# A change to a kernel

A Trainium2 kernel in raw Bass. Each change is traced through the code before it is run; then its result is given, and at the end why.

## The inputs

From the reference program:

~~~python
D_MODEL = 2048
BATCH = 1
SEQ = 1024
DEPTH = 1
CHUNK = 64
EPS = 1e-6
NEG_INF = -1e30
A_HEADS = 6
A_DK = 128
A_DV = 128
A_QF = A_HEADS * A_DK
A_WIDTH = A_HEADS * A_DV
B_HEADS = 5
B_DH = 128
B_WIDTH = B_HEADS * B_DH
B_PREV_CHUNKS = 8
B_BAND = B_PREV_CHUNKS + 1
REL_CLIP = 128
C_HEADS = 5
C_DK = 64
C_DV = 128
C_QK = C_HEADS * C_DK
C_WIDTH = C_HEADS * C_DV
ROPE_BASE = 10000.0
D_MIX = A_WIDTH + B_WIDTH + C_WIDTH
SPLIT_SIZES = (A_QF, A_QF, A_WIDTH, A_WIDTH,
               B_WIDTH, B_WIDTH, B_WIDTH, B_WIDTH,
               C_QK, C_QK, C_WIDTH, C_WIDTH)
D_IN = 2 * A_QF + 2 * A_WIDTH + 4 * B_WIDTH + 2 * C_QK + 2 * C_WIDTH
kernel_name = "hybrid_hgrn2_bandattn_retention"
_drawn_inputs = setup_inputs
def setup_inputs(seed: int = 0) -> dict:
    key = jax.random.key(seed)
    ks = jax.random.split(key, 8)
    x = jax.random.normal(ks[0], (BATCH, SEQ, D_MODEL), jnp.float32)
    w_in = jax.random.normal(ks[1], (DEPTH, D_MODEL, D_IN), jnp.float32) * D_MODEL ** -0.5
    norm_gain = 1.0 + 0.05 * jax.random.normal(ks[2], (DEPTH, D_MODEL), jnp.float32)
    lb_logits = 0.5 * jax.random.normal(ks[3], (DEPTH, A_QF), jnp.float32)
    hgrn_norm_gain = 1.0 + 0.05 * jax.random.normal(ks[4], (DEPTH, A_DV), jnp.float32)
    rel_bias = 0.1 * jax.random.normal(ks[5], (DEPTH, B_HEADS, 2 * REL_CLIP + 1), jnp.float32)
    w_out = jax.random.normal(ks[6], (DEPTH, D_MIX, D_MODEL), jnp.float32) * D_MIX ** -0.5
    final_gain = 1.0 + 0.05 * jax.random.normal(ks[7], (D_MODEL,), jnp.float32)
    return {"x": x, "w_in": w_in, "norm_gain": norm_gain, "lb_logits": lb_logits,
            "hgrn_norm_gain": hgrn_norm_gain, "rel_bias": rel_bias, "w_out": w_out,
            "final_gain": final_gain}
def setup_inputs(seed=0):
    import zlib
    import numpy as np
    out = dict(_drawn_inputs(seed))
    spreads = {}
    factors = {'hgrn_norm_gain': 3.414, 'rel_bias': 29.628}
    for name, (base, spread) in spreads.items():
        noise = np.random.default_rng([zlib.crc32(name.encode()), seed]).standard_normal(out[name].shape)
        drawn = base * np.exp(spread * noise) if base else spread * noise
        out[name] = __import__('jax').numpy.asarray(drawn.astype(out[name].dtype))
    for name, factor in factors.items():
        out[name] = (out[name] * factor).astype(out[name].dtype)
    return out
~~~

## The kernel

This version passes the check below. Parts that the changes do not touch are left out, as marked.

~~~python
from contextlib import ExitStack
import numpy as np
import concourse.bass as bass
from concourse import mybir
F32 = mybir.dt.float32
F32R = mybir.dt.float32r
I8 = mybir.dt.int8
ALU = mybir.AluOpType
ACT = mybir.ActivationFunctionType
AX_X = mybir.AxisListType.X
P = 128
D_MODEL, SEQ = 2048, 1024
# ... lines 13 to 15 left out
BLK = SEQ // P
HALF = 512
# ... lines 18 to 20 left out
A_HEADS, A_DK = 6, 128
# ... lines 22 to 59 left out
YSLOTS = 4
LEVELS = [64, 32, 16, 8, 4, 2, 1]
NL = len(LEVELS)
NM = NL - 1
# ... lines 64 to 70 stand in the diff
M0_C, M1_C = M0_B + B_HEADS * B_M0, M1_B + B_HEADS * B_M1
PARTS_C = A_HEADS * A_PARTS
M0_O = M0_C + C_HEADS * C_M0
def shape_tables():
# ... lines 75 to 80 left out
    start = np.ones((P, HALF), np.float32)
    start[:, ::P] = 0
    half = C_DK // 2
    freq = np.float32(10000.0) ** (-np.linspace(0.0, 1.0, half, dtype=np.float32))
    ang = np.arange(SEQ, dtype=np.float32)[:, None] * freq[None, :].astype(np.float32)
# ... lines 86 to 97 left out
def build(nc, xT, wi, w, wo, gain, lbl, hgain, relb, fgain, ident_d, level_d, start_d, rot_d, dec_d, outT):
    y_dram = nc.dram_tensor("y_scratch", (UNITS, P, SEQ), F32, kind="Internal").ap()
    z_dram = nc.dram_tensor("z_scratch", (TO, P, SEQ), F32, kind="Internal").ap()
    rel_dram = nc.dram_tensor("rel_scratch", (B_HEADS, BAND + P), F32, kind="Internal").ap()
    with ExitStack() as ctx:
        def sb(name, shape, dt=F32):
            return ctx.enter_context(nc.sbuf_tensor(name, shape, dt))
        def sem(name):
            return ctx.enter_context(nc.semaphore(name))
# ... lines 107 to 110 left out
        row = 4 * SEQ
        at = next_at()
        mv_hi = sb("mv_hi", [P, KB, SEQ], F32R)
        mv_lo = sb("mv_lo", [P, KB, SEQ], F32R)
        raws = over("raws", [P, RAWS, HALF], at + HK * row)
        sum_sq = [over(f"sum_sq{n}", [P, HALF], at + (HK + RAWS // 2) * row + n * row // 2) for n in range(2)]
        y_in = over("y_in", [P, YSLOTS, SEQ], at + (KB + HK) * row)
        acc_in = over("acc_in", [P, 2 * KB, SEQ], at)
# ... lines 119 to 123 left out
        arena = sb("arena", [P, 16, SEQ])
        in_hi = [over(f"in_hi{t}", [P, HK, HALF], arena_at + 8 * t * row, F32R) for t in range(2)]
        in_lo = [over(f"in_lo{t}", [P, HK, HALF], arena_at + (8 * t + 4) * row, F32R) for t in range(2)]
        x_first = over("x_first", [P, HK, HALF], arena_at + 8 * row)
        sq_first = over("sq_first", [P, HK, HALF], arena_at + 12 * row)
        rstd_at = next_at()
        rstd = sb("rstd", [P, SEQ])
# ... lines 131 to 133 left out
        part_hi = sb("part_hi", [P, HALF], F32R)
        part_lo = sb("part_lo", [P, HALF], F32R)
        stage = sb("stage", [P, SEQ])
        x_even = over("x_even", [P, SEQ], part_at)
        x_entry = [x_even, stage]
        in_raws = [over(f"in_raw{m}", [P, HALF], (at + 15 * row, at + 31 * row, rstd_at)[m // 2] + m % 2 * row // 2)
# ... lines 140 to 153 left out
        arena_r = over("arena_r", [P, 16, SEQ], arena_at, F32R)
        def arr(n):
            return arena[:, n, :]
        ones_f32 = stage[:, 0:P]
        def blocks(n):
            return arena[:, n, :].rearrange("p (c t) -> p c t", c=BLK)
        T2, GATE, VT, V, Y, ST, KDT, QE = range(8)
        K, LV1, LV0, B, T3, T1, Q, SC = range(8, 16)
# ... lines 162 to 173 left out
        def half(n):
            return slice(n * HALF, n * HALF + HALF)
# ... lines 176 to 195 left out
        prj = [ctx.enter_context(nc.psum_tensor(f"prj{n}", [P, SEQ], F32)) for n in range(2)]
        mix = [ctx.enter_context(nc.psum_tensor(f"mix{n}", [P, SEQ], F32)) for n in range(2)]
        def bank(s):
            return prj[(s // 2) % 2][:, half(s % 2)]
        def mixb(n):
            return mix[n][:, :].rearrange("p (c t) -> p c t", c=BLK)
# ... lines 202 to 232 left out
        filled = [sem("mix0_filled"), sem("mix1_filled")]
# ... lines 234 to 242 left out
        rstd_ready = sem("rstd_ready")
# ... lines 244 to 247 left out
        silu_sig = sem("silu_sig")
        silu_done = sem("silu_done")
# ... lines 250 to 258 left out
        k_ready = sem("k_ready")
# ... lines 260 to 264 left out
        lv_exp = sem("lv_exp")
        lv_ready = sem("lv_ready")
# ... lines 267 to 270 left out
        kd_ready = sem("kd_ready")
        end_ready = sem("end_ready")
        state_ready = sem("state_ready")
# ... lines 274 to 280 stand in the diff
        y_stored = sem("y_stored")
        bias_in = sem("bias_in")
        bias_ready = sem("bias_ready")
# ... lines 284 to 410 left out
        def _(sp):
# ... lines 412 to 450 left out
            def store_tile(g):
                sp.wait_ge(tile_evicted, g - IN_TILES + 1)
                sp.dma_start(z_dram[g], stage[:]).then_inc(z_stored, 16)
# ... lines 454 to 541 left out
            sp.wait_ge(filled[1], M1_C + C_M1 * C_HEADS)
# ... lines 543 to 584 left out
        def _(pool):
# ... lines 586 to 588 left out
            nc.gpsimd.tensor_tensor(ones[:], ones_f32, ones_f32, ALU.mult).then_inc(ones_ready, 1)
# ... lines 590 to 605 left out
            for n in range(IN_GRANULES, W0 + 2 * OPEN):
                q, done = wslot(n), n - IN_GRANULES
                pool.wait_ge(w_in[q], 16 * (done // NG + 1))
                nc.gpsimd.tensor_scalar(w_hi[q][:], w_sum[q][:], 1.0, None, ALU.mult).then_inc(w_hi_done, 1)
# ... lines 610 to 620 left out
        def _(pe):
# ... lines 622 to 636 left out
            def project(g, stages):
# ... lines 638 to 642 left out
                for k in range(KB):
# ... lines 644 to 648 left out
                    for wt, mv in ((w_hi, mv_hi), (w_hi, mv_lo), (w_lo, mv_hi)):
                        for side in range(2):
                            last = nc.tensor.matmul(
                                prj[pair][:, half(side)], wt[wslot(q)][:, kk, :], mv[:, k, half(side)],
# ... lines 653 to 658 left out
            def fill(n, before):
                if not (isinstance(before, int) and before == 0):
                    pe.wait_ge(drained[n], before)
            def transposes(n, src, wait, value, before):
                pe.wait_ge(const_in, 112)
                pe.wait_ge(wait, value)
                fill(n, before)
                for c in range(BLK):
                    last = nc.tensor.transpose(mixb(n)[:, c, :], blocks(src)[:, c, :], ident[:])
                last.then_inc(filled[n], 1)
            def a_vtr(u):
                return transposes(0, VT, z2_in, 16 * (u + 1), A_M0 * u + 4)
            def part_sums(out, use):
# ... lines 672 to 689 stand in the diff
                    m = n % 2
                    pe.wait_ge(lv_ready, 2 * (NM * u + n + 1))
                    fill(m, (A_M0 * u + n // 2) if m == 0 else (A_M1 * u + 1 + n // 2))
                    size = LEVELS[n]
                    for c in range(BLK):
                        if n < WIDE:
                            for early in range(0, P, 2 * size):
                                late = early + size
                                out_row = early + size * (c % 2)
                                last = nc.tensor.matmul(
                                    mixb(m)[out_row:out_row + size, c, late:late + size],
                                    blocks(LV[n % 2])[:, c, early:early + size],
                                    blocks(LV[n % 2])[:, c, late:late + size], start=True, stop=True)
                        else:
                            for at in range(0, P, ROWS):
                                part = blocks(LV[n % 2])[:, c, at:at + ROWS]
                                last = nc.tensor.matmul(mixb(m)[at:at + ROWS, c, at:at + ROWS], part, part,
                                                        start=True, stop=True)
                    last.then_inc(filled[m], 1)
                return stage
            def a_kdtr(u):
                def stage():
                    transposes(1, T3, kd_ready, u + 1, A_M1 * u + 4)
                    a_vtr(u)
                return stage
            def a_state(u):
                def stage():
                    pe.wait_ge(drained[1], A_M1 * u + 5)
                    pe.wait_ge(drained[0], A_M0 * u + 5)
                    for c in range(BLK - 1):
                        last = nc.tensor.matmul(mixb(1)[:, c, :], blocks(KDT)[:, c, :],
                                                blocks(V)[:, c, :], start=True, stop=True)
                    last.then_inc(filled[1], 1)
                return stage
            def a_out(u):
                def stage():
                    pe.wait_ge(drained[1], A_M1 * u + 6)
                    pe.wait_ge(qe_ready, u + 1)
                    fill(0, A_M0 * u + 5)
                    for c in range(BLK):
                        last = nc.tensor.matmul(mixb(0)[:, c, :], blocks(V)[:, c, :],
                                                blocks(SC)[:, c, :], start=True, stop=(c == 0))
                        if c > 0:
                            last = nc.tensor.matmul(mixb(0)[:, c, :], blocks(ST)[:, c, :],
                                                    blocks(QE)[:, c, :], start=False, stop=True)
                    last.then_inc(filled[0], 1)
                return stage
            def sum_squares(n, use, half, before):
                def stage():
                    cols = slice(half * HALF, half * HALF + HALF)
                    if half == 0:
                        fill(n, before)
                    last = part_sums(mix[n][:, cols], use + half)
# ... lines 743 to 749 stand in the diff
                nk = max(2, min(p + 1, B_BAND))
                first, out_at = max(p, nk - 1) + 1 - nk, score_at(p)
                cuts = [0, nk * P] if nk < B_BAND else [0, 3 * P, nk * P]
                for lo, hi in zip(cuts, cuts[1:]):
                    keys = slice(first * P + lo, first * P + hi)
                    for wt, mv in ((BQH, BKH), (BQH, BK), (BQ, BKH)):
                        last = nc.tensor.matmul(
                            mix[0][:, out_at + lo:out_at + hi], arena_r[:, wt, p * P:p * P + P],
                            arena_r[:, mv, keys], start=(wt == BQH and mv == BKH), stop=(wt == BQ))
                last.then_inc(filled[0], 1)
            def b_ptr(i, p):
                pe.wait_ge(p_ready, BLK * i + p + 1)
                fill(1, M1_B + B_M1 * i + 2 * p)
                nk = min(p + 1, B_BAND)
                for j in range(nk):
                    last = nc.tensor.transpose(mixb(1)[:, j, :], blocks(BP[p % 2])[:, j, :], ident[:])
                last.then_inc(filled[1], 1)
            def b_pv(i, p):
                fill(1, M1_B + B_M1 * i + 2 * p + 1)
                nk = min(p + 1, B_BAND)
                for j in range(nk):
                    last = nc.tensor.matmul(mixb(1)[:, 5, :], blocks(V)[:, p + 1 - nk + j, :],
                                            blocks(BT[p % 2])[:, j, :], start=(j == 0),
                                            stop=(j == nk - 1))
                last.then_inc(filled[1], 1)
            def b_visit(i, n):
                def stage():
                    if n >= 2:
                        b_pv(i, n - 2)
                    if n < BLK:
                        b_scores(i, n)
                    if 1 <= n <= BLK:
                        b_ptr(i, n - 1)
                return stage
# ... lines 784 to 789 left out
            def c_scores(i):
                def stage():
                    pe.wait_ge(c_k, i + 1)
                    pe.wait_ge(c_rot, i + 1)
                    fill(1, M1_C + C_M1 * i + 1)
                    for c in range(BLK):
                        last = nc.tensor.matmul(mixb(1)[:, c, :], blocks(CK)[:, c, :],
                                                blocks(CQK)[:, c, :], start=True, stop=True)
                    last.then_inc(filled[1], 1)
                return stage
            def c_state(i):
                def stage():
                    pe.wait_ge(drained[1], M1_C + C_M1 * i + 1)
                    fill(0, M0_C + C_M0 * i + 1)
                    kt = arena[:, CKT, 0:BLK * C_DK].rearrange("p (c k) -> p c k", c=BLK)
                    for c in range(BLK - 1):
                        last = nc.tensor.matmul(mixb(0)[0:C_DK, c, :], kt[:, c, :],
                                                blocks(V)[:, c, :], start=True, stop=True)
                    last.then_inc(filled[0], 1)
                return stage
            def c_out(i):
                def stage():
                    pe.wait_ge(drained[0], M0_C + C_M0 * i + 2)
                    pe.wait_ge(c_qd, i + 1)
                    fill(1, M1_C + C_M1 * i + 2)
                    for c in range(BLK):
                        last = nc.tensor.matmul(mixb(1)[:, c, :], blocks(V)[:, c, :],
                                                blocks(CSC)[:, c, :], start=True, stop=(c == 0))
                        if c > 0:
                            last = nc.tensor.matmul(mixb(1)[:, c, :], blocks(CST)[:, c, :],
                                                    blocks(CQD)[:, c, :], start=False, stop=True)
                    last.then_inc(filled[1], 1)
                return stage
            def c_ss(i, half):
                return sum_squares(0, PARTS_C + 2 * i, half, M0_C + C_M0 * i + 2)
            def ones_product(n):
# ... lines 826 to 836 stand in the diff
            for st in range(OPEN, IN_STEPS):
                pe.wait_ge(in_acc_done, st - 3)
                for q in range(2):
# ... lines 840 to 845 left out
            def put(slot, *parts):
                before = stages[slot]
                def stage():
                    before()
                    for part in parts:
                        part()
# ... lines 852 to 859 stand in the diff
                put(b + 13, a_level(u, 4))
                put(b + 15, a_level(u, 5))
                put(b + 16, a_near(u))
                put(b + 17, a_kdtr(u))
                put(b + 18, a_state(u))
                put(b + 20, a_out(u))
                put(b + 22, a_ss(u, 0))
                put(b + 24 if u < A_HEADS - 1 else b + 23, a_ss(u, 1))
            for i in range(B_HEADS):
                b = B_FROM + B_EACH * i
                put(b, b_vtr(i))
                for n in range(BLK + 2):
                    put(b + 1 + n, b_visit(i, n))
            for i in range(C_HEADS - 1):
                b = C_AT[i]
                put(b, c_ktr(i), c_vtr(i))
                put(b + 1, c_scores(i))
                put(b + 2, c_state(i))
                put(b + 4, c_out(i))
                put(b + 5, c_ss(i, 0))
                put(b + 6, c_ss(i, 1))
            last_c = C_HEADS - 1
            for slot_at, part in ((223, c_ktr), (224, c_scores), (225, c_vtr), (227, c_state), (229, c_out)):
                put(slot_at, part(last_c))
            put(231, c_ss(last_c, 0))
# ... lines 885 to 910 left out
            def output_ss(n):
                pe.wait_ge(fsq_added, last_square[n] + 1)
                nc.tensor.matmul(mix[0][:, half(n)], ones[:].bitcast(F32), sum_sq[n][:], start=True,
# ... lines 914 to 922 left out
        def _(act):
# ... lines 924 to 934 left out
            def sigmoid_exp(m, at=T2):
                act.wait_ge(silu_clamped, m + 1)
                exp(arr(at), arr(at), scale=-1.0).then_inc(silu_exp, 1)
            def sigmoid_ln(m, at=T2):
                act.wait_ge(silu_exp, m + 1)
                ln(arr(at), arr(at), bias=1.0).then_inc(silu_log, 1)
            def sigmoid_inv(m, at=T2):
                act.wait_ge(silu_log, m + 1)
                exp(arr(at), arr(at), scale=-1.0).then_inc(silu_sig, 1)
# ... lines 944 to 947 left out
            def copy_v(fills):
                act.wait_ge(filled[0], fills)
                nc.scalar.activation(arr(V), mix[0][:], ACT.Copy).then_inc(drained[0], 1)
            def part_high(src):
                nc.scalar.activation(part_hi[:], src, ACT.Copy).then_inc(parts_hi, 1)
# ... lines 953 to 1010 left out
            def in_rms(n, nth):
                act.wait_ge(ss_ready, nth)
                inv_rms(mix[1][:, half(n)], mix[1][:, half(n)], D_MODEL, (rms_log, 1, nth)
                        ).then_inc(rstd_ready, 1)
# ... lines 1015 to 1025 left out
            def evict_until(slot):
                while pe_slot["next"] < DIRECT and 2 * NG * (pe_slot["next"] - IN_TILES + 1) <= slot:
# ... lines 1028 to 1032 left out
                    nc.scalar.activation(stage[:], prj[std_pair(g)][:], ACT.Copy).then_inc(tile_evicted, 1)
# ... lines 1034 to 1040 left out
            def a_z_second(u):
# ... lines 1042 to 1045 left out
                exp(arr(K), arr(T3), scale=-1.0).then_inc(z_sig, 1)
# ... lines 1047 to 1049 left out
            def qe_exp_of(u):
                act.wait_ge(b_ready, 2 * u + 2)
                exp(arr(QE), arr(B)).then_inc(qe_exp, 1)
                exp(end_dec[:, :], blocks(B)[:, :, P - 1]).then_inc(end_ready, 1)
# ... lines 1054 to 1070 left out
            for v in range(IN_STEPS):
# ... lines 1072 to 1082 left out
                if v == 6 * IN_PAIRS + 4:
                    act.wait_ge(w_used, 2 * 6 * IN_PAIRS)
                    load_z(0, K, z0_in)
# ... lines 1086 to 1096 left out
                    a_z_second(0)
                if v == 6 * IN_PAIRS + 9:
                    sigmoid(0, Q)
                if v == 6 * IN_PAIRS + 13:
# ... lines 1101 to 1108 stand in the diff
            load_z(2, VT, z2_in)
            qe_exp_of(0)
            h_high(13)
            def a_unit(u):
                b = A_FROM + A_EACH * u
                if u > 0:
                    a_z_first(u)
                    a_z_second(u)
                    sigmoid(2 * u, Q)
                    norm_first(0, A_M0 * u, 2 * u, u - 1)
# ... lines 1119 to 1136 stand in the diff
                evict_until(b + 6)
                for n in range(2, NM):
                    lv_exp_of(u, n)
                    evict_until(b + (8, 9, 11, 12)[n - 2])
# ... lines 1141 to 1144 left out
                exp(arr(LV0)[:, 0:HALF], arr(LV0)[:, 0:HALF]).then_inc(near_exp, 1)
                act.wait_ge(near_prod, 2 * u + 2)
                act.wait_ge(filled[1], A_M1 * u + 1)
                part_high(arr(LV0)[:, 0:HALF])
                load_z(4 * u + 4, K if u < A_HEADS - 1 else BQ, z0_in)
                if u == A_HEADS - 1:
                    load_z(TB + 1, BK, z3_in)
                act.wait_ge(silu_done, 2 * u + 2)
                load_z(4 * u + 5 if u < A_HEADS - 1 else TB + 3, T1, z1_in)
                evict_until(b + 13)
                act.wait_ge(filled[1], A_M1 * u + 5)
                nc.scalar.activation(arr(KDT), mix[1][:], ACT.Copy).then_inc(drained[1], 1)
                copy_v(A_M0 * u + 5)
                evict_until(b + 17)
                load_z(4 * u + 6, VT, z2_in)
            def norm_first(n_o, o_fills, gate, m):
                act.wait_ge(silu_done, gate)
                act.wait_ge(filled[n_o], o_fills)
                nc.scalar.activation(arr(T2), mix[n_o][:], ACT.Square).then_inc(osq_ready, 1)
                act.wait_ge(osq_ready, m + 1)
                part_high(arr(T2)[:, 0:HALF])
            def norm_second(first_used):
                act.wait_ge(first_part_used, first_used)
                part_high(arr(T2)[:, HALF:SEQ])
            def norm_ln(n_ss, ss_fills, stored):
                act.wait_ge(filled[n_ss], ss_fills)
                act.wait_ge(y_stored, stored)
                act.wait_ge(ones_ready, 2)
                ln(arr(Y), mix[n_ss][:], scale=1.0 / P, bias=eps_sb[:, 0:1]).then_inc(drained[n_ss], 1)
# ... lines 1174 to 1179 left out
                    nc.scalar.activation(arena_r[:, dst, :], arr(src), ACT.Copy).then_inc(bq_high, 1)
            for u in range(A_HEADS):
                a_unit(u)
# ... lines 1183 to 1189 stand in the diff
            def b_unit(i):
                if i > 0:
                    store_y(B0 + i - 1)
# ... lines 1193 to 1199 left out
                for n in range(BLK + 2):
# ... lines 1201 to 1216 left out
                    if 1 <= n <= BLK:
                        width = min(n, B_BAND) * P
                        act.wait_ge(filled[1], M1_B + B_M1 * i + 2 * n - 1)
                        nc.scalar.activation(arr(BT[(n - 1) % 2])[:, 0:width], mix[1][:, 0:width],
# ... lines 1221 to 1229 left out
                act.wait_ge(silu_done, 2 * A_HEADS + i + 1)
# ... lines 1231 to 1246 left out
            def c_unit(i):
# ... lines 1248 to 1253 left out
                else:
                    sigmoid(m)
                    act.wait_ge(filled[1], M1_C + C_M1 * i + 2)
# ... lines 1257 to 1266 left out
                norm_first(1, M1_C + C_M1 * i + 3, m + 1, A_HEADS + i)
                if not late:
                    scaled_k(i + 1)
# ... lines 1270 to 1276 stand in the diff
                if late:
                    store_y(UNITS - 2)
                    partner(i + 1)
# ... lines 1280 to 1293 left out
            act.wait_ge(filled[1], M1_C)
# ... lines 1295 to 1306 left out
            load_y(3)
            for n in range(4):
                first_hi(n)
# ... lines 1310 to 1316 stand in the diff
            norm_ln(0, M0_C + C_M0 * i + 3, 16 * UNITS)
            norm_exp(0, M0_C + C_M0 * i + 3)
            store_y(UNITS - 1)
            first_hi(HK - 1)
            def comb_high(idx):
                act.wait_ge(comb_sum, HK + idx + 1)
                if len(y_terms(idx)) == 2:
                    src = mix[0][:, half(idx % 2)]
# ... lines 1325 to 1341 left out
            def final_rms(n, done):
                act.wait_ge(fss_ready, done + 1)
                inv_rms(mix[0][:, half(n)], mix[0][:, half(n)], D_MODEL,
# ... lines 1345 to 1359 left out
        def _(dve):
# ... lines 1361 to 1365 left out
            def evict(g, dst):
                dve.wait_ge(w_used, std_used(g))
                return tt(arr(dst), prj[std_pair(g)][:], rstd[:], ALU.mult)
            def landed(t, dst, arrived, count):
# ... lines 1370 to 1372 left out
                return tt(arr(dst), arr(dst), rstd[:], ALU.mult)
            def silu_clamp(m, at=T2):
                ts(arr(at), arr(T1), -SAFE, None, ALU.max).then_inc(silu_clamped, 1)
# ... lines 1376 to 1379 left out
            def silu_finish(m, dst, scale, at=T2):
                dve.wait_ge(silu_sig, m + 1)
                stt(out=arr(dst), in0=arr(T1), scalar=scale, in1=arr(at), op0=ALU.mult,
                    op1=ALU.mult).then_inc(silu_done, 1)
            def states(m, n, rows, st, fills, decay):
                dve.wait_ge(filled[n], fills)
                for c in range(BLK - 1):
                    cur = blocks(st)[0:rows, c + 1, :]
                    inc = mixb(n)[0:rows, c, :]
                    if c == 0:
                        new = nc.vector.tensor_copy(cur, inc)
                    else:
                        dve.wait_ge(state_ready, (BLK - 2) * m + c)
                        new = stt(out=cur, in0=blocks(st)[0:rows, c, :], scalar=decay(c), in1=inc,
                                  op0=ALU.mult, op1=ALU.add)
# ... lines 1395 to 1398 left out
            def first_lo_of(i):
                dve.wait_ge(in_comb_hi, i + 1)
                stt(out=in_lo[0][:, i, :], in0=x_first[:, i, :], scalar=gain_sb[:, i:i + 1],
                    in1=in_hi[0][:, i, :].bitcast(F32), op0=ALU.mult, op1=ALU.subtract).then_inc(in_comb_lo, 1)
# ... lines 1403 to 1415 left out
            def in_comb_low(idx):
# ... lines 1417 to 1419 left out
                if len(in_terms(idx)) == 2:
                    new = tt(out, mix[0][:, half(e)], hi, ALU.subtract)
                else:
                    k = HK * in_terms(idx)[0][0] + idx % HK
                    new = stt(out=out, in0=x_entry[e][:, half(0)], scalar=gain_sb[:, k:k + 1], in1=hi,
                              op0=ALU.mult, op1=ALU.subtract)
                new.then_inc(in_comb_lo, 1)
            def in_add_square(q):
# ... lines 1428 to 1435 left out
                if q in (0, HK):
                    new = nc.vector.tensor_copy(mix[1][:, half(n)], square)
                elif q == sum_done[n]:
                    new = tt(square, mix[1][:, half(n)], square, ALU.add)
                else:
                    new = tt(mix[1][:, half(n)], mix[1][:, half(n)], square, ALU.add)
                new.then_inc(in_sq_added, 1)
            def in_accumulate(st):
# ... lines 1444 to 1447 left out
                for c, sign in IN_PRODUCTS[j][4]:
                    out = in_acc(p, c)
                    if j < 2:
                        last = (nc.vector.tensor_copy(out, bank(st)) if sign > 0
                                else ts(out, bank(st), -1.0, None, ALU.mult))
# ... lines 1453 to 1455 left out
            def in_scale(k):
                v, p, c = spills[k]
                dve.wait_ge(rstd_ready, 2)
                dve.wait_ge(in_acc_done, v + 1)
                out = in_acc(p, c)
                by = rstd[:, half(c[1])] if v == IN_STEPS - 1 else mix[1][:, half(c[1])]
                if v == IN_STEPS - 1:
                    dve.wait_ge(rstd_ready, 3)
                tt(out, out, by, ALU.mult).then_inc(in_scaled, 1)
            def h_low(s):
                k = H_ROWS[s]
                dve.wait_ge(h_hi, s + 1)
                stt(out=mv_lo[:, k, :], in0=x_row(k), scalar=gain_sb[:, k:k + 1],
                    in1=mv_hi[:, k, :].bitcast(F32), op0=ALU.mult, op1=ALU.subtract).then_inc(h_lo, 1)
# ... lines 1470 to 1478 left out
            def bounds():
# ... lines 1480 to 1482 left out
                tt(lb_all[:, 2, :], lb_all[:, 0, :], lb_all[:, 1, :], ALU.mult).then_inc(start_dve, 1)
# ... lines 1484 to 1486 left out
                ts(lb_all[:, 1, :], lb_all[:, 0, :], -1.0, 1.0, ALU.mult, ALU.add).then_inc(start_dve, 1)
# ... lines 1488 to 1490 left out
            def lv_diff_of(u, n):
                size = LEVELS[n]
                if n >= 2:
                    m = n % 2
                    dve.wait_ge(filled[m], (A_M0 * u + n // 2) if m == 0 else (A_M1 * u + 1 + n // 2))
                b, lv = lv_view(B, size), lv_view(LV[n % 2], size)
                ref = b[:, :, 0, size - 1:size].to_broadcast([P, SEQ // (2 * size), size])
                tt(lv[:, :, 1, :], b[:, :, 1, :], ref, ALU.subtract).then_inc(lv_diff, 1)
                tt(lv[:, :, 0, :], ref, b[:, :, 0, :], ALU.subtract).then_inc(lv_diff, 1)
            def lv_mult(u, n):
                size = LEVELS[n]
                lv = lv_view(LV[n % 2], size)
                dve.wait_ge(lv_exp, NM * u + n + 1)
                tt(lv[:, :, 1, :], lv[:, :, 1, :], lv_view(Q, size)[:, :, 1, :],
                   ALU.mult).then_inc(lv_ready, 1)
                tt(lv[:, :, 0, :], lv[:, :, 0, :], lv_view(K, size)[:, :, 0, :],
                   ALU.mult).then_inc(lv_ready, 1)
            def near_diff_of(u):
                dve.wait_ge(filled[0], A_M0 * u + 3)
                b = lv_view(B, 1)
                tt(arr(LV0)[:, 0:HALF], b[:, :, 1, 0], b[:, :, 0, 0], ALU.subtract).then_inc(near_diff, 1)
            def near_mult(u):
                dve.wait_ge(near_exp, u + 1)
                near = arr(LV0)[:, 0:HALF]
                tt(near, near, lv_view(Q, 1)[:, :, 1, 0], ALU.mult).then_inc(near_prod, 1)
                dve.wait_ge(near_prod, 2 * u + 1)
                tt(near, near, lv_view(K, 1)[:, :, 0, 0], ALU.mult).then_inc(near_prod, 1)
            def part_low(src, use):
                dve.wait_ge(parts_hi, use + 1)
                tt(part_lo[:], src, part_hi[:].bitcast(F32), ALU.subtract).then_inc(parts_split, 1)
            def near_drain(u):
                dve.wait_ge(filled[0], A_M0 * u + 4)
                dve.wait_ge(drained[1], A_M1 * u + 4)
                nc.vector.memset(wait_pad[:], 0.0)
                odd = blocks(SC).rearrange("p c (t two) -> p c t two", two=2)[:, :, :, 1]
                mask = level[:, NM - WIDE:NM - WIDE + 1, 1::2].to_broadcast([P, BLK, P // 2])
                nc.vector.copy_predicated(odd, mask, mix[0][:, 0:HALF].rearrange(
                    "p (c t) -> p c t", c=BLK)).then_inc(drained[0], 1)
            def lv_drain(u, n):
                m, size = n % 2, LEVELS[n]
                dve.wait_ge(filled[m], (A_M0 * u + 1 + n // 2) if m == 0 else (A_M1 * u + 2 + n // 2))
                dve.wait_ge(drained[1 - m], (A_M1 * u + 1 + n // 2) if m == 0 else (A_M0 * u + 1 + n // 2))
                if n < WIDE:
                    for early in range(0, P, 2 * size):
                        late = early + size
                        for odd in range(2):
                            row = early + size * odd
                            last = nc.vector.tensor_copy(blocks(SC)[early:early + size, odd::2, late:late + size],
                                                         mixb(m)[row:row + size, odd::2, late:late + size])
# ... lines 1540 to 1543 left out
                nc.vector.copy_predicated(blocks(SC), mask, mixb(m)).then_inc(drained[m], 1)
            def a_head(u):
                nc.vector.tensor_copy(lb_now[:], lb_all[:, :, u:u + 1]).then_inc(lb_copied, 1)
                dve.wait_ge(z0_in, 16 * (u + 1))
                ts(arr(LV1), arr(K), -SAFE, None, ALU.max).then_inc(z_clamped, 1)
                dve.wait_ge(z_clamped, u + 1)
                ts(arr(LV0), arr(K), SAFE, 0.0, ALU.add, ALU.min).then_inc(z_under, 1)
                dve.wait_ge(z1_in, 16 * (2 * u + 1))
                silu_clamp(2 * u, Q)
            def a_logf(u):
# ... lines 1554 to 1556 left out
                stt(out=arr(LV0), in0=arr(LV0), scalar=lb_now[:, 2, :], in1=arr(B), op0=ALU.mult,
# ... lines 1558 to 1560 left out
                tt(arr(LV0), arr(LV0), arr(T3), ALU.subtract).then_inc(logf_ready, 1)
            def a_key(u):
                dve.wait_ge(z_sig, u + 1)
                stt(out=arr(K), in0=arr(LV1), scalar=lb_now[:, 1, :], in1=arr(K), op0=ALU.mult,
                    op1=ALU.mult).then_inc(k_ready, 1)
            def a_scan(u):
                dve.wait_ge(logf_ready, u + 1)
                for half in range(2):
                    cols = slice(half * HALF, half * HALF + HALF)
                    nc.vector.tensor_tensor_scan(arr(B)[:, cols], scan_mask[:], arr(LV0)[:, cols], 0.0,
                                                 ALU.mult, ALU.add).then_inc(b_ready, 1)
            def kd_diff_of(u):
                dve.wait_ge(b_ready, 2 * u + 2)
# ... lines 1574 to 1585 stand in the diff
            def qe_mult(u):
                dve.wait_ge(qe_exp, u + 1)
                tt(arr(QE), arr(QE), arr(Q), ALU.mult).then_inc(qe_ready, 1)
            def a_unit(u):
                if u > 0:
                    a_logf(u)
                    a_key(u)
                    a_scan(u)
# ... lines 1594 to 1613 stand in the diff
                    if n + 2 < NM:
                        lv_diff_of(u, n + 2)
                    if n == 4:
                        near_diff_of(u)
# ... lines 1618 to 1623 left out
                        dve.wait_ge(z1_in, 16 * (2 * u + 2))
                        silu_clamp(2 * u + 1)
                    if n + 2 < NM:
                        lv_mult(u, n + 2)
# ... lines 1628 to 1634 stand in the diff
                dve.wait_ge(end_ready, u + 1)
                states(u, 1, P, ST, A_M1 * u + 6, lambda c: end_dec[:, c:c + 1])
            def a_finish_out(u):
                scale_y(u, u, 2 * u + 2, 0, A_M0 * u + 6, hgain_sb[:, 0:1])
            def rms_y(u, m, n, scale):
                dve.wait_ge(orms_ready, m + 1)
                stt(out=arr(Y), in0=mix[n][:], scalar=scale, in1=arr(Y), op0=ALU.mult,
                    op1=ALU.mult).then_inc(drained[n], 1)
            def gate_y(gate, n, o_drain):
                dve.wait_ge(drained[n], o_drain)
                dve.wait_ge(silu_done, gate)
                tt(arr(Y), arr(Y), arr(GATE), ALU.mult).then_inc(y_ready, 1)
# ... lines 1647 to 1661 left out
            for v in range(IN_STEPS):
# ... lines 1663 to 1674 left out
                    bounds()
                if 1 <= v < OPEN:
                    for q in range(3 * v - 3, min(3 * v, HK)):
                        in_add_square(q)
# ... lines 1679 to 1685 stand in the diff
                    if sp_of[0] == v:
                        in_scale(k)
                if v in h_at:
                    h_low(h_at[v])
# ... lines 1690 to 1696 left out
                if v == 6 * IN_PAIRS + 11:
                    a_scan(0)
                if v == 6 * IN_PAIRS + 12:
# ... lines 1700 to 1706 stand in the diff
            for u in range(A_HEADS):
                a_unit(u)
            def b_block(i, p):
                nk = min(p + 1, B_BAND)
                w, m = nk * P, p % 2
                dve.wait_ge(filled[0], M0_B + B_M0 * i + 2 + p)
                if p >= 2:
                    dve.wait_ge(filled[1], M1_B + B_M1 * i + 2 * p - 3)
                stt(out=arr(BP[m])[:, 0:w], in0=mix[0][:, score_at(p):score_at(p) + w], scalar=B_DH ** -0.5,
                    in1=bias[:, 0:w][:, ::-1], op0=ALU.mult, op1=ALU.add).then_inc(drained[0], 1)
# ... lines 1717 to 1722 left out
                ts(arr(BP[m])[:, 0:w], arr(BP[m])[:, 0:w], row_inv[:, m, :], None,
                   ALU.mult).then_inc(p_ready, 1)
            def b_out(i, p):
                if p == 0:
                    dve.wait_ge(y_stored, 16 * (B0 + i) + 16)
                dve.wait_ge(filled[1], M1_B + B_M1 * i + 2 * p + 2)
                nc.vector.tensor_copy(blocks(Y)[:, p, :], mixb(1)[:, 5, :]).then_inc(drained[1], 1)
# ... lines 1730 to 1740 left out
            def b_unit(i):
# ... lines 1742 to 1763 left out
                dve.wait_ge(silu_done, 2 * A_HEADS + i + 1)
                dve.wait_ge(drained[1], M1_B + B_M1 * (i + 1))
                tt(arr(Y), arr(Y), arr(GATE), ALU.mult).then_inc(y_ready, 1)
            landed(TB + 2, VT, z2_in, A_HEADS + 1).then_inc(v_ready, 1)
            b_qk(0)
            part_low(arr(T2)[:, 0:HALF], PARTS_C - 2)
            b_low(0)
            part_low(arr(T2)[:, HALF:SEQ], PARTS_C - 1)
# ... lines 1772 to 1786 left out
            def rotate(i):
                dve.wait_ge(c_partner, 4 * i + 4)
                tt(arr(T3), arr(T3), arr(CSIN), ALU.mult).then_inc(c_sin, 1)
                tt(arr(CQK), arr(CQK), arr(CCOS), ALU.mult).then_inc(c_cos, 1)
# ... lines 1791 to 1793 left out
            def q_decay(i):
                dve.wait_ge(c_rot, i + 1)
                dve.wait_ge(cdec_in, 16 * i + 16)
                if i > 0:
                    dve.wait_ge(filled[1], M1_C + C_M1 * i)
                tt(blocks(CQD), blocks(CQK), dec[:, None, P:2 * P].to_broadcast([P, BLK, P]),
                   ALU.mult).then_inc(c_qd, 1)
            def key_decay(i):
                dve.wait_ge(filled[1], M1_C + C_M1 * i + 1)
                ts(arena[:, CKT, 0:BLK * C_DK].rearrange("p (c k) -> p c k", c=BLK),
                   mixb(1)[:, :, C_DK:P], dec[:, 2 * P:2 * P + 1], C_DK ** -0.5, ALU.mult,
                   ALU.mult).then_inc(drained[1], 1)
            def score_decay(i):
                dve.wait_ge(filled[1], M1_C + C_M1 * i + 2)
                tt(blocks(CSC), mixb(1), dec[:, None, 0:P].to_broadcast([P, BLK, P]),
                   ALU.mult).then_inc(drained[1], 1)
# ... lines 1810 to 1918 left out
            def scale_half(n, first, end):
                dve.wait_ge(fin_rstd, 2 - n)
                for t in range(first, end):
                    out = acc(t // 2, (t % 2, n))
                    stt(out=out, in0=out, scalar=fgain_sb[:, t:t + 1], in1=mix[0][:, half(n)],
                        op0=ALU.mult, op1=ALU.mult).then_inc(out_ready, 1)
# ... lines 1925 to 1939 left out
def layouts(x, w_in, norm_gain, lb_logits, hgrn_norm_gain, rel_bias, w_out, final_gain):
    sizes = [A_HEADS * A_DK] * 4 + [B_HEADS * B_DH] * 4 + [C_HEADS * C_DK] * 2 + [C_HEADS * P] * 2
    at = np.concatenate([[0], np.cumsum(sizes)])
# ... lines 1943 to 1976 left out
~~~

## The check

Each version is built for the chip and then run in the instruction-level simulator with its race detector on. The run must end, and the outputs must be finite and agree with the reference within bounds. A version can fail by a data race, a semaphore race, a deadlock, NaN or inf, wrong values, a read of memory that it has not written, or a refusal by the build. The simulator fills memory that was never written with NaN and refuses most reads of bytes that still belong to an earlier tile.

## Change 1, to the kernel above

~~~diff
--- before.py
+++ after.py
@@ -64,7 +64,7 @@
 WIDE = 2
 ROWS = 32
 A_M0, A_M1 = 6, 7
-A_PARTS = 5
+A_PARTS = 3
 B_M0, B_M1 = 1 + BLK, 2 * BLK
 C_M0, C_M1 = 3, 3
 M0_B, M1_B = A_HEADS * A_M0, A_HEADS * A_M1
@@ -274,7 +274,6 @@
         parts_hi = sem("parts_hi")
         parts_split = sem("parts_split")
         first_part_used = sem("first_part_used")
-        diag_prod = sem("diag_prod")
         osq_ready = sem("osq_ready")
         orms_ready = sem("orms_ready")
         y_ready = sem("y_ready")
@@ -672,18 +671,23 @@
                 pe.wait_ge(parts_split, use + 1)
                 nc.tensor.matmul(out, ones[:], part_hi[:], start=True, stop=False)
                 return nc.tensor.matmul(out, ones[:], part_lo[:], start=False, stop=True)
-            def a_diag(u, side):
+            def a_diag(u):
                 def stage():
-                    if side == 0:
-                        pe.wait_ge(rstd_ready, 3)
-                        fill(1, A_M1 * u)
-                    last = part_sums(mix[1][:, half(side)], A_PARTS * u + side)
-                    last.then_inc(first_part_used if side == 0 else filled[1], 1)
+                    pe.wait_ge(rstd_ready, 3)
+                    pe.wait_ge(k_ready, u + 1)
+                    pe.wait_ge(silu_done, 2 * u + 1)
+                    fill(1, A_M1 * u)
+                    for c in range(BLK):
+                        for at in range(0, P, ROWS):
+                            last = nc.tensor.matmul(mixb(1)[at:at + ROWS, c, at:at + ROWS],
+                                                    blocks(K)[:, c, at:at + ROWS], blocks(Q)[:, c, at:at + ROWS],
+                                                    start=True, stop=True)
+                    last.then_inc(filled[1], 1)
                 return stage
             def a_near(u):
                 def stage():
                     fill(0, A_M0 * u + 3)
-                    part_sums(mix[0][:, 0:HALF], A_PARTS * u + 2).then_inc(filled[0], 1)
+                    part_sums(mix[0][:, 0:HALF], A_PARTS * u).then_inc(filled[0], 1)
                 return stage
             def a_level(u, n):
                 def stage():
@@ -743,7 +747,7 @@
                     last.then_inc(first_part_used if half == 0 else filled[n], 1)
                 return stage
             def a_ss(u, half):
-                return sum_squares(1, A_PARTS * u + 3, half, A_M1 * u + 6)
+                return sum_squares(1, A_PARTS * u + 1, half, A_M1 * u + 6)
             def b_scores(i, p):
                 pe.wait_ge(bq_low, 2 * i + 2)
                 fill(0, M0_B + B_M0 * i + 1 + p)
@@ -826,11 +830,6 @@
                 pe.wait_ge(in_sq_added, sum_done[n] + 1)
                 nc.tensor.matmul(mix[1][:, half(n)], ones[:].bitcast(F32), stage[:, half(1)], start=True,
                                  stop=True).then_inc(ss_ready, 1)
-            def a_diag_level(u):
-                def stage():
-                    a_diag(u, 1)()
-                    a_level(u, 0)()
-                return stage
             pe.wait_ge(ones_ready, 3)
             for n in range(2 * OPEN):
                 in_product(n, range(GRAN * (n // OPEN), GRAN * (n // OPEN) + GRAN))
@@ -852,8 +851,8 @@
                 stages[slot] = stage
             for u in range(A_HEADS):
                 b = A_FROM + A_EACH * u
-                put(b + 6, a_diag(u, 0))
-                put(b + 8, a_diag_level(u))
+                put(b + 7, a_diag(u))
+                put(b + 8, a_level(u, 0))
                 put(b + 9, a_level(u, 1))
                 put(b + 11, a_level(u, 2))
                 put(b + 12, a_level(u, 3))
@@ -1101,8 +1100,6 @@
                     kd_exp_of(0)
                     lv_exp_of(0, 0)
             act.wait_ge(in_comb_lo, HK + IN_COMBS)
-            act.wait_ge(diag_prod, 1)
-            part_high(arr(SC)[:, 0:HALF])
             lv_exp_of(0, 1)
             h_high(12)
             act.wait_ge(w_used, IN_GRANULES)
@@ -1119,18 +1116,14 @@
                     kd_exp_of(u)
                     qe_exp_of(u)
                     lv_exp_of(u, 0)
-                    norm_second(2 * u)
+                    norm_second(u)
                     norm_ln(1, A_M1 * u, 16 * u)
-                    act.wait_ge(diag_prod, u + 1)
-                    part_high(arr(SC)[:, 0:HALF])
                     norm_exp(1, A_M1 * u)
                     evict_until(b + 4)
                 act.wait_ge(silu_done, 2 * u + 1)
                 load_z(4 * u + 3, T1, z1_in)
                 if u > 0:
                     lv_exp_of(u, 1)
-                act.wait_ge(first_part_used, 2 * u + 1)
-                part_high(arr(SC)[:, HALF:SEQ])
                 if u == 0:
                     h_high(14)
                     h_high(15)
@@ -1183,7 +1176,7 @@
             norm_first(0, M0_B, 2 * A_HEADS, A_HEADS - 1)
             load_bias(0)
             b_high(0)
-            norm_second(2 * A_HEADS)
+            norm_second(A_HEADS)
             norm_ln(1, M1_B, 16 * A_HEADS)
             norm_exp(1, M1_B)
             evict_until(A_FROM + A_EACH * A_HEADS + 4)
@@ -1270,7 +1263,7 @@
                     if i < C_HEADS - 3:
                         act.wait_ge(silu_done, m + 1)
                         load_z(TC + 3 * i + 5, T1, z1_in)
-                norm_second(2 * A_HEADS + i + 1)
+                norm_second(A_HEADS + i + 1)
                 norm_ln(0, M0_C + C_M0 * i + 3, 16 * (C0 + i) + 16)
                 norm_exp(0, M0_C + C_M0 * i + 3)
                 evict_until(b + 6)
@@ -1310,7 +1303,7 @@
             for n in range(4, HK):
                 load_y(n)
             norm_first(1, M1_C + C_M1 * i + 3, m, A_HEADS + i)
-            norm_second(2 * A_HEADS + i + 1)
+            norm_second(A_HEADS + i + 1)
             sigmoid(m, GATE)
             for n in range(4, HK - 1):
                 first_hi(n)
@@ -1574,12 +1567,8 @@
                 dve.wait_ge(k_ready, u + 1)
                 ends = blocks(B)[:, :, P - 1:P].to_broadcast([P, BLK, P])
                 tt(blocks(T3), ends, blocks(B), ALU.subtract).then_inc(kd_diff, 1)
-            def a_diag_prod(u):
+            def a_query(u):
                 silu_finish(2 * u, Q, A_DK ** -0.5, Q)
-                dve.wait_ge(silu_done, 2 * u + 1)
-                if u > 0:
-                    dve.wait_ge(filled[0], A_M0 * u)
-                tt(arr(SC), arr(Q), arr(K), ALU.mult).then_inc(diag_prod, 1)
             def kd_mult(u):
                 dve.wait_ge(kd_exp, u + 1)
                 tt(arr(T3), arr(T3), arr(K), ALU.mult).then_inc(kd_ready, 1)
@@ -1594,20 +1583,20 @@
                     kd_diff_of(u)
                     part_low(arr(T2)[:, 0:HALF], A_PARTS * u - 2)
                     lv_diff_of(u, 0)
-                    a_diag_prod(u)
+                    a_query(u)
                     part_low(arr(T2)[:, HALF:SEQ], A_PARTS * u - 1)
                     lv_diff_of(u, 1)
                     qe_mult(u)
-                    part_low(arr(SC)[:, 0:HALF], A_PARTS * u)
                     kd_mult(u)
                     lv_mult(u, 0)
                     a_finish_out(u - 1)
-                part_low(arr(SC)[:, HALF:SEQ], A_PARTS * u + 1)
                 lv_mult(u, 1)
                 if u == 0:
                     h_low(14)
                     h_low(15)
                 dve.wait_ge(filled[1], A_M1 * u + 1)
+                if u > 0:
+                    dve.wait_ge(filled[0], A_M0 * u)
                 tt(blocks(SC), mixb(1), ident[:, None, :].to_broadcast([P, BLK, P]),
                    ALU.mult).then_inc(drained[1], 1)
                 for n in range(NM):
@@ -1628,7 +1617,7 @@
                     if n == 4:
                         near_mult(u)
                         silu_finish(2 * u + 1, GATE, 1.0)
-                        part_low(arr(LV0)[:, 0:HALF], A_PARTS * u + 2)
+                        part_low(arr(LV0)[:, 0:HALF], A_PARTS * u)
                 near_drain(u)
                 if u < A_HEADS - 1:
                     a_head(u + 1)
@@ -1679,7 +1668,6 @@
                 if v == IN_STEPS - 1:
                     dve.wait_ge(w_split, IN_GRANULES)
                     nc.vector.tensor_copy(rstd[:], mix[1][:]).then_inc(rstd_ready, 1)
-                    part_low(arr(SC)[:, 0:HALF], 0)
                     lv_mult(0, 0)
                 in_accumulate(v)
                 for k, sp_of in enumerate(spills):
@@ -1700,7 +1688,7 @@
                     kd_diff_of(0)
                     lv_diff_of(0, 0)
                 if v == 6 * IN_PAIRS + 13:
-                    a_diag_prod(0)
+                    a_query(0)
                     lv_diff_of(0, 1)
             h_low(12)
             h_low(13)
~~~

### Trace

**Step 1. Hunks in order.**
- `A_PARTS` 5→3: part use numbers, and `PARTS_C` 30→18.
- Semaphore `diag_prod` deleted.
- `a_diag(u)`: 32×32 matmuls of `K` and `Q` into `mixb(1)` diagonal blocks, then `filled[1]`; waits on `rstd_ready`, `k_ready`, `silu_done`, `drained[1]`. `a_near` uses part `3u`.
- `a_ss`: parts `3u+1`, `3u+2`.
- `a_diag_level` deleted; slots become b+7 for diag and b+8 for level 0.
- ACT prologue and `a_unit`: three `part_high(SC)` deleted with waits on `diag_prod` and `first_part_used`.
- `norm_second` arguments: `u`, `A_HEADS`, `A_HEADS+i+1` (twice).
- `a_diag_prod` becomes `a_query`: the own-engine `silu_done` wait, the `filled[0]` wait and the `SC` product go.
- DVE `a_unit`: two `part_low(SC)` deleted; `filled[0]` wait placed before the `SC` write; near part renumbered.
- Input loop: `part_low(SC, 0)` deleted; `a_query(0)` replaces the product.

**Step 2. Part numbering.** For u=0, near is 0 and ss is 1, 2. DVE at u=1 uses `3-2=1` and `3-1=2`. For u=5, near is 15 and ss 16, 17; the B entry uses `PARTS_C - 2`=16 and 17. C starts at 18. `parts_hi` and `parts_split` receive one increment per use in that order, so the counts agree.

**Step 3. `first_part_used`.** Only the half 0 of each sum of squares increments it now. At u=1 `norm_second(1)` needs `a_ss(0,0)`. Entry to B needs 6, given by `a_ss(5,0)`. C i=0 needs 7, and the last unit i=4 needs 11. These match.

**Step 4. Is `part_hi` overwritten while the PE reads it?** Near at u: its previous use is `a_ss(u-1,1)`, whose completion brings `filled[1]` to 7u, and ACT waits `filled[1], A_M1*u+1` first. `norm_first` follows near(u-1), and waits `filled[0]` at 6u, later in PE order, where matmuls complete in program order. `part_low` follows `parts_hi`. For u=0 no sum precedes near, and the `in_comb_lo` wait that guards `x_even` remains. No overwrite arises.

**Step 5. Diag matmul legality and values.** Contraction is over 128 partitions; output is 32 partitions starting at 0, 32, 64 or 96, with 32 fp32 columns, inside one bank. Both operands are fp32 in SBUF. Element (t,t) is the sum over p of K[p,t]·Q[p,t], which is the earlier diagonal sum. Every group has `start=True, stop=True`, so clearing the bits harms no open group.

**Step 6. Does the full read of `mixb(1)` meet NaN outside the blocks?** `tt(blocks(SC), mixb(1), ident...)` reads all 1024 columns on 128 partitions. At u=0 both halves held inverse RMS values, which were copied by `tensor_copy(rstd[:], mix[1][:])`. At u≥1 both halves held sums of squares from `a_ss`. These are finite, and PSUM data is kept when bits are cleared, so the product with 0 is 0.

**Step 7. Reads of K and Q by the PE.** `k_ready` u+1 and `silu_done` 2u+1 cover the writes: increments of `silu_done` come as Q(u), GATE(u), Q(u+1). K is reloaded by ACT only after `filled[1]` 7u+1. Q is overwritten by `silu_clamp(2*u, Q)` in `a_head(u+1)`, after DVE waited on the same fill. Both are ordered.

**Step 8. SC.** The earlier reader is `a_out(u-1)`, whose increment makes `filled[0]` 6u. That wait stands before the write. At u=0 the PE's operand reads of the arena precede diag in PE order, and `filled[1]` is waited on.

**Step 9. Can it deadlock?** At u=1, PE needs drained[1]=7 (ACT `norm_ln`) and silu_done=3. DVE reaches `a_query(1)` after `part_low` 1, which needs only ACT's `norm_first`. ACT's `norm_second(1)` needs `a_ss(0,0)`, which preceded the old diag at b+6. DVE then does `part_low` 2, PE does ss half 1, ACT drains. ACT's `evict_until(b+4)` refers to projections before b+7. No cycle is visible.

**Step 10. What did the removed `dve.wait_ge(silu_done, 2*u+1)` cover?** `silu_finish(2u, Q, ..., Q)` writes all of Q on DVE. Readers on DVE before the next DVE wait that reaches this write must be listed. The u≥1 sequence is now:
`a_query(u)`; `part_low(T2 second, 3u-1)`; `lv_diff_of(u,1)`; `qe_mult(u)`, which runs `tt(arr(QE), arr(QE), arr(Q))`.
- `part_low` waits `parts_hi` 3u. ACT reaches it after `norm_second(u)`, which waits `first_part_used` u, from the PE sum that needs `parts_split` 3u-1. That split is the first `part_low`, issued before `a_query`. The write of Q is not implied.
- `lv_diff_of(u,1)` has no wait, since n<2.
- `qe_mult` waits `qe_exp` u+1. ACT's `qe_exp_of` waits `b_ready` 2u+2 and precedes `norm_second`; nothing there waits on `silu_done`.
- `lv_mult(u,0)` also reads Q, with `lv_exp` 7u-class count `NM*u+1`, again issued by ACT before its `silu_done` wait.
`lv_exp_of(u,1)` follows ACT's `silu_done` wait, so `lv_mult(u,1)` is covered.

**Step 11. Does queue order close it?** ScalarE and VectorE queues are FIFO, but the Trainium skill's VectorE page says the DRAIN does not make a same-engine read-after-write safe and that the compiler treats it as needing a semaphore. It also says one intervening DVE op removed the measured stale read; three stand between here, so values would probably be right on silicon. The kernel's own style guards such distances: `lv_drain` waits on the previous level's `drained` although `lv_diff_of` and `lv_mult` lie between. The write and read of Q stay without an ordering edge.

**Step 12. u=0.** `a_query(0)` is followed by input steps with PE round trips; the place of `qe_mult(0)` is left out, so no claim is made.

**Step 13. Weighing.** Numbering, PSUM use, SC ordering and progress hold. The fault met first is the unordered DVE read of Q by `qe_mult(1)` after `silu_finish(2, Q)`, present on every schedule as a missing edge. The residual doubt is whether the detector accepts DVE queue order across three intervening instructions. The forecast is a data race.

Verdict before the run: it fails with a data race (chance of passing: 32 in 100).

### Result

The version failed with a data race.

~~~text
RaceCondition: Single-core race (core 0)
READ(arena) without proper synchronization with prior op WRITE(arena) which is DVE instruction #549, but this READ is only synchronized with DVE instructions through #545.
Prior Instruction I-18505 : DVE TensorScalarPtr wait:S[silu_sig]>=1 out=[dt.float32@arena_set+14336:[[16384, 128], [1, 1024]]] in=[dt.float32@arena_set+13312:[[16384, 128], [1, 1024]], 0.08838834764831845, dt.float32@arena_set+14336:[[16384, 128], [1, 1024]]] op0=AluOpType.mult reverse0=False op1=AluOpType.mult reverse1=False apply_transpose=False is_tensor_scalar_addr=False is_scalar_tensor_tensor=True is_tensor_tensor_scan=False negate_second_output=False  update:S[silu_done]++1
Current Instruction I-18511 : DVE TensorTensor wait:S[lv_exp]>=1 out=[dt.float32@arena_set+10304:[[16384, 128], [128, 8], [1, 64]]] in=[dt.float32@arena_set+10304:[[16384, 128], [128, 8], [1, 64]], dt.float32@arena_set+14400:[[16384, 128], [128, 8], [1, 64]]] op=AluOpType.mult  update:S[lv_ready]++1
~~~

## Trying a fix

Step 10 found this fault for u≥1; in the message DVE instruction #549 writes `Q` at arena+14336, and `lv_mult(0, 0)` reads it from 14400 while synchronized only through #545. Returning the removed own-engine `silu_done` wait to `a_query` covers `lv_mult(u, 0)` and `qe_mult(u)` for every unit.

~~~diff
--- before.py
+++ after.py
@@ -1570,4 +1570,5 @@
             def a_query(u):
                 silu_finish(2 * u, Q, A_DK ** -0.5, Q)
+                dve.wait_ge(silu_done, 2 * u + 1)
             def kd_mult(u):
                 dve.wait_ge(kd_exp, u + 1)
~~~

The wait counts the increment of `silu_finish` itself, the instruction just before it on DVE, so it orders every later DVE read of `Q` and cannot block on another engine. The part numbers, the `SC` guard and the PE waits recount correctly. The remaining risk is a second race behind the first, in an ordering that the removed `diag_prod` or `part_low` waits supplied to left-out lines. Chance of passing: 84 in 100.

The patched version passed the check.

The run confirms that the restored wait removes the reported race and that no second fault showed; the patched version was not run on a chip. The patch cures the fault by restoring one deleted line. "for every unit" rests on a likely guess for `qe_mult(0)`, whose call is left out. Waits in `lv_mult` and `qe_mult` are another place.

## Why change 1 failed

The rule, from the message and the Trainium skill's VectorE page, is that issue order on DVE does not order a read after a write. Before the change, `a_diag_prod` waited for `silu_done` right after the write, which covered every later DVE read of `Q`. On a chip, harm is unlikely: the page reports that one intervening DVE op removed the measured stale read, and here the two subtractions of `lv_diff_of(0, 1)` stand between. That measurement is no guarantee.

The trace in hindsight. Step 10 decided it: it asked what the removed wait covered and named `lv_mult(u,0)` and `qe_mult`, though only for u≥1.

Step 12 falls short: "the place of `qe_mult(0)` is left out, so no claim is made". The printed `lv_mult(0, 0)` also reads `Q`, and it is the reported read. The "PE round trips" do not cover the write.

Step 13 is false in "The fault met first is the unordered DVE read of Q by `qe_mult(1)`". The first is in `lv_mult(0, 0)`, after the unit 0 finish.

Step 10's "7u-class count" is false: `NM` is 6, so the count is 6u+1.

The result settles step 13's doubt: the checker rejects DVE queue order despite intervening instructions. In the patched version one wait after the write in `a_query` covers the u≥1 reads too.

To carry over. When a same-engine semaphore wait is deleted along with the instruction it preceded, list at least every later read on that engine of the bytes it covered, the prologue's first unit included, and find a wait or an explicit drain for each.
